# A change to a kernel

A Trainium2 kernel in raw Bass. Each change is traced through the code before it is run; then its result is given, and at the end why.

## The inputs

From the reference program:

~~~python
D_MODEL = 1024
BATCH = 1
SEQ = 256
DEPTH = 1
EPS = 1e-6
ROPE_THETA = 500000.0
Q_BLOCK = 128
MLA_HEADS = 8
MLA_Q_LORA = 256
MLA_KV_LORA = 128
MLA_NOPE = 64
MLA_ROPE = 32
MLA_V = 64
DSA_HEADS = 8
DSA_HEAD_DIM = 64
DSA_ROT = DSA_HEAD_DIM // 4
IDX_HEADS = 8
IDX_DIM = 64
IDX_ROT = IDX_DIM // 4
TOPK_MAX = 256
N_EXPERTS = 32
TOP_K = 4
D_FF = 1024
SWIGLU_LIMIT = 7.0
SWIGLU_ALPHA = 1.702
EXPERT_BLOCK = 256
IN_SPLITS = (MLA_Q_LORA, MLA_KV_LORA, MLA_ROPE,
             DSA_HEADS * DSA_HEAD_DIM, DSA_HEAD_DIM, DSA_HEAD_DIM,
             IDX_HEADS * IDX_DIM, IDX_DIM, IDX_HEADS,
             D_MODEL, D_MODEL)
D_IN = 256 + 128 + 32 + 512 + 64 + 64 + 512 + 64 + 8 + D_MODEL + D_MODEL
kernel_name = 'hybrid_mla_dsa_gated_moe_block'
_drawn_inputs = setup_inputs
def setup_inputs(seed: int = 0) -> dict:
    key = jax.random.key(seed)
    ks = jax.random.split(key, 20)
    f32 = jnp.float32
    L = DEPTH
    def nrm(k, shape, scale):
        return jax.random.normal(k, shape, f32) * scale
    def gain(k, shape):
        return 1.0 + 0.1 * jax.random.normal(k, shape, f32)
    return {
        'x': nrm(ks[0], (BATCH, SEQ, D_MODEL), 1.0),
        'positions': jnp.tile(jnp.arange(SEQ, dtype=jnp.int32)[None, :], (BATCH, 1)),
        'attn_norm_g': gain(ks[1], (L, D_MODEL)),
        'w_in': nrm(ks[2], (L, D_MODEL, D_IN), D_MODEL ** -0.5),
        'mla_q_norm_g': gain(ks[3], (L, MLA_Q_LORA)),
        'mla_w_uq': nrm(ks[4], (L, MLA_Q_LORA, MLA_HEADS * (MLA_NOPE + MLA_ROPE)), MLA_Q_LORA ** -0.5),
        'mla_kv_norm_g': gain(ks[5], (L, MLA_KV_LORA)),
        'mla_w_ukv': nrm(ks[6], (L, MLA_KV_LORA, MLA_HEADS * (MLA_NOPE + MLA_V)), MLA_KV_LORA ** -0.5),
        'w_branch_mla': nrm(ks[7], (L, MLA_HEADS * MLA_V, D_MODEL), (MLA_HEADS * MLA_V) ** -0.5),
        'w_branch_dsa': nrm(ks[8], (L, DSA_HEADS * DSA_HEAD_DIM, D_MODEL), (DSA_HEADS * DSA_HEAD_DIM) ** -0.5),
        'w_out': nrm(ks[9], (L, D_MODEL, D_MODEL), D_MODEL ** -0.5),
        'ffn_norm_g': gain(ks[10], (L, D_MODEL)),
        'router_w': nrm(ks[11], (L, D_MODEL, N_EXPERTS), D_MODEL ** -0.5),
        'router_b': nrm(ks[12], (L, N_EXPERTS), 0.01),
        'w_gate_up': nrm(ks[13], (L, N_EXPERTS, D_MODEL, 2 * D_FF), D_MODEL ** -0.5),
        'b_gate_up': nrm(ks[14], (L, N_EXPERTS, 2 * D_FF), 0.02),
        'w_down': nrm(ks[15], (L, N_EXPERTS, D_FF, D_MODEL), D_FF ** -0.5),
        'b_down': nrm(ks[16], (L, N_EXPERTS, D_MODEL), 0.02),
        'final_norm_g': gain(ks[17], (D_MODEL,)),
    }
def setup_inputs(seed=0):
    import zlib
    import numpy as np
    out = dict(_drawn_inputs(seed))
    spreads = {}
    factors = {'b_gate_up': 5.161, 'b_down': 5.973}
    for name, (base, spread) in spreads.items():
        noise = np.random.default_rng([zlib.crc32(name.encode()), seed]).standard_normal(out[name].shape)
        drawn = base * np.exp(spread * noise) if base else spread * noise
        out[name] = __import__('jax').numpy.asarray(drawn.astype(out[name].dtype))
    for name, factor in factors.items():
        out[name] = (out[name] * factor).astype(out[name].dtype)
    return out
~~~

## The kernel

This version passes the check below. Parts that the changes do not touch are left out, as marked.

~~~python
from contextlib import ExitStack
import numpy as np
import concourse.bass as bass
from concourse import mybir
ALU = mybir.AluOpType
ACT = mybir.ActivationFunctionType
AXX = mybir.AxisListType.X
F32 = mybir.dt.float32
F32R = mybir.dt.float32r
I32 = mybir.dt.int32
P = 128
TOKENS, D = 256, 1024
TT = TOKENS // P
# ... lines 14 to 19 left out
Q_LORA, KV_LORA, NOPE, ROPE, V_DIM = 256, 128, 64, 32, 64
QK = NOPE + ROPE
# ... lines 22 to 29 left out
EXPERTS, EXP_K, FF = 32, 4, 1024
LIMIT, ALPHA = 7.0, 1.702
SLOTS = 64
CHUNKS = TOKENS // SLOTS
TABLE = EXPERTS * (CHUNKS + 1)
KC = D // P
BLK = 512
UNIT = KC * BLK
HALF = BLK // 2
RING = 6
# ... lines 40 to 42 left out
SLOTS_W = 2 * UNITS
HALVED = (0, 1, 4, 5)
PARTS = {7: 2, 8: 2, 9: 4, 10: 4, 11: 4}
ORDER = (6, 7, 1, 8, 2, 3, 4, 9, 10, 5, 0, 11)
Z_UNITS = [[(C_QI, 512)], [(C_KB, 128), (C_KI, HD + HEADS)], [(C_QB, 512)], [(0, C_QB)]]
BATCHES = [(0, (0, 1, 2, 3)), (0, (4, 5, 6, 7)),
           (1, (0, 1)), (1, (2, 3)), (1, (4, 5)), (1, (6, 7))]
# ... lines 50 to 56 stand in the diff
CONST = {"ident": P, "ones": P, "slot": P, "before": P, "causal": P, "invfreq": ROPE // 2}
CONST_AT = {}
for _name, _n in CONST.items():
    CONST_AT[_name] = sum(CONST[k] for k in CONST_AT)
KEPT = CONST_AT["before"]
def constants():
    r = np.arange(P)
    part = {
        "ident": np.eye(P),
        "before": (r[:, None] < r[None, :]),
        "ones": np.ones((P, P)),
        "slot": np.broadcast_to(r[None, :] % SLOTS, (P, P)),
# ... lines 69 to 73 left out
def build(nc, x, positions, attn_norm_g, w_in, mla_q_norm_g, mla_w_uq, mla_kv_norm_g, mla_w_ukv,
# ... lines 75 to 78 left out
    with ctx:
        def sb(name, shape, dt=F32, scope=ctx):
            return scope.enter_context(nc.sbuf_tensor(name, shape, dt))
        def sem(name):
            return ctx.enter_context(nc.semaphore(name))
        cst = sb("cst", [P, KEPT])
        xs = sb("x_res", [P, TT, D])
        bias_gu = sb("bias_gu", [P, EXPERTS, 16])
        stat = sb("stat", [P, 16])
        posc = sb("posc", [P, TT, TABLE])
        gates = sb("gates", [P, TT, TABLE])
        n_items = sb("n_items", [P, 2], I32)
        g_tok = sb("g_tok", [P, 2, 4])
        def fb(name, shape, dt=F32):
            return sb(name, shape, dt, front)
# ... lines 94 to 127 left out
        qmT = x1T_flat[0:QK, :].rearrange("p (h t) -> p h t", h=HEADS)
        bd = fb("bd", [P, D])
        sq = fb("sq", [P, D])
        rstd_row = sq[:, BLK:BLK + TOKENS]
        z_kv = sq[:, 0:TT * 200].rearrange("p (t n) -> p t n", t=TT)
# ... lines 133 to 140 stand in the diff
        g_q = fb("g_q", [P, 2])
        g_kv = fb("g_kv", [P, 1])
        pos_i = fb("pos_i", [P, TT], I32)
        pos_f = fb("pos_f", [P, TT])
        ang = fb("ang", [P, 2, TT, 16])
# ... lines 146 to 153 left out
        rw = fb("rw", [P, KC, EXPERTS])
        rb = fb("rb", [P, EXPERTS])
        front.close()
        raw = sb("raw", [P, SLOTS_W, UNIT])
        gub = sb("gub", [P, 2, BLK])
# ... lines 159 to 166 stand in the diff
        final_g = raw[:, ORDER[0], 0:D]
        B = [ctx.enter_context(nc.psum_tensor(f"bank{i}", [P, BLK], F32)) for i in range(8)]
        ZB, TB, SB, VB = B[0:2], B[2:4], B[4:6], B[6:8]
        TURN = TB + SB
        IDX_BANKS = (SB, TB, SB)
        ACC, GU, PREP, DN = B[0:4], B[4:6], B[6], B[7]
        def const(name, rows=P):
            a = CONST_AT[name]
            if a < KEPT:
                return cst[0:rows, a:a + CONST[name]]
            return cst2[0:rows, a - KEPT:a - KEPT + CONST[name]]
        ident = const("ident")
        x_in = [sem(f"x_in{t}") for t in range(TT)]
        cst_in = sem("cst_in")
        cst2_in = sem("cst2_in")
# ... lines 182 to 187 left out
        bd_in = sem("bd_in")
# ... lines 189 to 193 left out
        dve_step = sem("dve_step")
# ... lines 195 to 259 left out
        lg_ps = sem("lg_ps")
        lg_mx = sem("lg_mx")
        lg_ex = sem("lg_ex")
        sel_ok = sem("sel_ok")
        gate_ok = sem("gate_ok")
# ... lines 265 to 271 stand in the diff
        hot_ok = sem("hot_ok")
        gated_ok = sem("gated_ok")
        gath_ps = sem("gath_ps")
        gath_ev = sem("gath_ev")
        xT_ps = sem("xT_ps")
        xT_ok = sem("xT_ok")
# ... lines 278 to 286 left out
        bias_ok = sem("bias_ok")
# ... lines 288 to 337 left out
        def landed_expert(eng, j, place):
            slot = ORDER[place % SLOTS_W]
            eng.wait_ge(raw_in[slot], 16 * j + (16 * (place // SLOTS_W + 1) + arrived(slot)))
# ... lines 341 to 356 left out
            def step(ins):
                n[0] += 1
                ins.then_inc(signal, 1)
                eng.wait_ge(signal, n[0])
# ... lines 361 to 363 left out
        def _(sp):
            sp.dma_start(xs[:, 0, :], x[0, 0:P, :]).then_inc(x_in[0], 16)
            def load_front(n):
                if n >= RING:
                    used_up(sp, n - RING)
                done = raw_in[n % RING]
# ... lines 370 to 373 left out
                elif n == 1:
                    at = 0
                    for c0, w in Z_UNITS[1]:
                        sp.dma_start(unit3(1, 200)[:, :, at:at + w], w_in_v[:, :, c0:c0 + w]).then_inc(done, 16)
                        at += w
                elif n < 4:
                    c0, w = Z_UNITS[n][0]
                    sp.dma_start(unit3(n, w), w_in_v[:, :, c0:c0 + w]).then_inc(done, 16)
                elif n == U_UP:
                    sp.dma_start(up_kv, w_ukv_v).then_inc(done, 16)
                    sp.dma_start(up_q, w_uq_v).then_inc(done, 16)
                elif n < U_BR:
                    c0 = GATES_AT + (n - U_G) * BLK
                    sp.dma_start(unit3(n), w_in_v[:, :, c0:c0 + BLK]).then_inc(done, 16)
                elif n < U_WO:
                    sp.dma_start(br_w[n - U_BR], w_br_v[n - U_BR]).then_inc(done, 16)
                else:
                    c0 = (n - U_WO) * BLK
                    sp.dma_start(unit3(n), w_out_v[:, :, c0:c0 + BLK]).then_inc(done, 16)
            def load_gate_up(e, u, slot):
                sp.dma_start(raw[:, slot, :], w_gu_v[e, u // 2, :, u % 2 * UNIT:(u % 2 + 1) * UNIT]).then_inc(raw_in[slot], 16)
            def load_down(e, u, slot):
                sp.dma_start(raw[:, slot, :], w_dn_v[e, u]).then_inc(raw_in[slot], 16)
            load_front(0)
            sp.dma_start(xs[:, 1, :], x[0, P:2 * P, :]).then_inc(x_in[1], 16)
            sp.dma_start(cst[:, P:KEPT], consts[:, P:KEPT]).then_inc(rest_in, 16)
            load_front(1)
            for q in range(4):
                sp.dma_start(bgu[q * EXPERTS:(q + 1) * EXPERTS, :], b_gate_up[0, :, q * BLK:(q + 1) * BLK]).then_inc(small_in, 16)
# ... lines 403 to 407 left out
            sp.dma_start(g_tok[:, :, :], ffn_norm_g[0].rearrange("(h p c) -> p h c", h=2, c=4)).then_inc(bd_in, 16)
            for q in range(4):
                sp.dma_start(bd[q * EXPERTS:(q + 1) * EXPERTS, :], b_down[0]).then_inc(bd_in, 16)
# ... lines 411 to 439 left out
            def load_round(j, last, opening=False):
# ... lines 441 to 448 left out
                def load_parts(k, src):
                    sp.wait_ge(used, SLOTS_W * j + (k + 1 - SLOTS_W))
                    n = PARTS.get(k, 1)
                    for c in range(n):
                        at = slice(c * UNIT // n, (c + 1) * UNIT // n)
                        done = part_in[k][c] if c < n - 1 else raw_in[ORDER[k]]
                        sp.dma_start(raw[:, ORDER[k], at], src(at)).then_inc(done, 16)
# ... lines 456 to 470 left out
                if last:
                    for u in range(GU_UNITS):
                        load_parts(4 + u, lambda at: w_gu_v[odd, u // 2, :, u % 2 * UNIT + at.start:u % 2 * UNIT + at.stop])
                    for u in range(DN_UNITS):
                        load_parts(8 + u, lambda at: w_dn_v[even, u, :, at])
                    for u in range(DN_UNITS):
                        load_parts(10 + u, lambda at: w_dn_v[odd, u, :, at])
                else:
                    for u in range(GU_UNITS):
                        if opening and 4 + u in HALVED:
                            load_halves(4 + u, odd, u)
                        else:
                            load(4 + u, load_gate_up, odd, u)
                    for u in range(DN_UNITS):
# ... lines 485 to 493 stand in the diff
            sp.wait_ge(used, SLOTS_W * pairs + (1 - SLOTS_W))
            for n in range(2):
                sp.dma_start(final_g[:, n * BLK:(n + 1) * BLK],
                             final_norm_g[n * BLK:(n + 1) * BLK].partition_broadcast(P)).then_inc(final_in, 16)
            for n in range(2):
                at = slice(n * BLK, (n + 1) * BLK)
                sp.wait_ge(o_ok, n + 1)
                sp.dma_start(out[0, 0:P, at], xs[:, 0, at]).then_inc(out_done, 16)
            sp.wait_ge(o_ok, 3)
            sp.dma_start(out[0, P:2 * P, 0:BLK], xs[:, 1, 0:BLK]).then_inc(out_done, 16)
            sp.wait_ge(out_done, 16 * 2 * TT)
        @block.tensor
        def _(pe):
# ... lines 507 to 510 left out
            def turned(o, src):
                return pe.transpose(o, src, ident)
            def open_clock(n):
                for _ in range(n):
                    pe.matmul(B[6][:, 0:P], work[:, 0, 0:P], work[:, 0, 0:P], start=True, stop=True)
# ... lines 516 to 518 left out
            def turn_x(t):
                pe.wait_ge(x_in[t], 16)
                for c in range(KC):
                    tr = turned(B[2 + 2 * t + c // 4][:, (c % 4) * P:(c % 4 + 1) * P], xs[:, t, c:D:KC])
                    if c % 4 == 3:
                        tr.then_inc(hT_ps, 1)
# ... lines 525 to 574 left out
            def turn_pairs(zq, signal):
                for j in range(4):
                    for t in range(TT):
                        a = (j % 2) * TOKENS + t * P
                        tr = turned(TB[j // 2][:, a:a + P], zq[:, t, j * P:(j + 1) * P])
                    if j % 2:
                        tr.then_inc(signal, 1)
                for t in range(TT):
                    tr = turned(VB[0][:, t * P:(t + 1) * P], kk[:, t, :, :].rearrange("p a d -> p (a d)"))
                tr.then_inc(signal, 1)
# ... lines 585 to 602 left out
            for c in range(4):
                tr = turned(B[7][:, c * P:(c + 1) * P], bgu[:, c:BLK:4])
            tr.then_inc(bgu_ps, 1)
# ... lines 606 to 622 left out
            for c in range(2):
                for t in range(TT):
                    tr = turned(TB[0][:, c * TOKENS + t * P:c * TOKENS + (t + 1) * P],
                                      z_ml[:, t, c:Q_LORA:2])
            tr.then_inc(c_ps, 1)
            for t in range(TT):
                tr = turned(TB[1][:, t * P:(t + 1) * P], z_ml[:, t, Q_LORA:Q_LORA + KV_LORA])
            tr.then_inc(c_ps, 1)
# ... lines 631 to 635 left out
            for t in range(TT):
                at = slice(t * P, (t + 1) * P)
# ... lines 638 to 640 left out
                gemm(SB[1][:, 0:256], lambda c: c_qT[:, c, at], lambda c: up_q[:, c, BLK:768], 2).then_inc(up_ps, 1)
# ... lines 642 to 651 left out
            for j in range(4):
                for i, (src, out_ok) in enumerate(((q_ml, mq_ok), (k_ml, mk_ok))):
                    if j >= 2:
                        pe.wait_ge(out_ok, j - 1)
                    for h in (2 * j, 2 * j + 1):
                        for t in range(TT):
                            a = (h % 2) * TOKENS + t * P
                            tr = turned(TURN[(2 * j + i) % 4][0:QK, a:a + P], src[:, t, h, :])
                    tr.then_inc(mT_ps, 1)
# ... lines 661 to 671 left out
            def turn_probs(b):
# ... lines 673 to 675 left out
                for m in range(4):
                    at = (m % 2) * 2 + m // 2 if b >= 8 else m
                    tr = turned(TB[b % 2][:, at * P:(at + 1) * P], prob[:, b % 2, m * P:(m + 1) * P])
                tr.then_inc(pT_ps, 1)
            def values(b):
                t, heads = BATCHES[b]
                pe.wait_ge(pT_ok, b + 1)
                for kt in range(t + 1):
                    for n, h in enumerate(heads):
                        m = n * (t + 1) + kt
                        half = V_DIM * (h % 2)
# ... lines 687 to 689 left out
            def pair_values(b):
# ... lines 691 to 694 left out
                at = (heads[0] // 2) * P
# ... lines 696 to 745 left out
            def turn_x1(t, chunks, bank):
                pe.wait_ge(x1_ok, 2 * t + chunks[0] // 4 + 1)
                for k, c in enumerate(chunks):
                    tr = turned(bank[:, k * P:(k + 1) * P], xs[:, t, c * P:(c + 1) * P])
                tr.then_inc(x1T_ps, 1)
            def logits(t, chunks=range(KC)):
                for c in chunks:
                    mm = pe.matmul(B[t][:, 0:EXPERTS], x1T[:, c, t * P:(t + 1) * P], rw[:, c, :], start=c == 0, stop=c == KC - 1)
                if KC - 1 in chunks:
                    mm.then_inc(lg_ps, 1)
            def stay_warm(n):
                for _ in range(n):
                    pe.matmul(B[2][:, 0:P], const("ones"), ident, start=True, stop=True)
# ... lines 759 to 761 left out
            turn_x1(0, range(4), B[4])
            turn_x1(0, range(4, 8), B[5])
            project(1, 0, range(4, 8))
            project(1, 1, range(4))
            turn_x1(1, range(4), B[6])
            pe.wait_ge(x1T_ok, 2)
            pe.wait_ge(rw_ok, 1)
            logits(0)
# ... lines 770 to 775 stand in the diff
            pe.wait_ge(x1T_last, 1)
# ... lines 777 to 790 stand in the diff
            def gather():
                for t in range(TT):
                    for half in range(2):
                        mm = pe.matmul(PREP[half * SLOTS:(half + 1) * SLOTS, :], onehot[:, t, :],
                                       xs[:, t, half * BLK:(half + 1) * BLK], start=t == 0, stop=t == TT - 1)
                mm.then_inc(gath_ps, 1)
            def turn_tokens(i):
                pe.wait_ge(gath_ev, i + 1)
                for c in range(4):
                    tr = turned(PREP[:, c * P:(c + 1) * P], ev[:, c:BLK:4])
# ... lines 801 to 811 stand in the diff
                for t in range(TT):
                    for n in range(2):
                        rows = slice((2 * t + n) * EXPERTS, (2 * t + n + 1) * EXPERTS)
# ... lines 815 to 824 stand in the diff
                    tr = turned(PREP[:, t * P:(t + 1) * P], gated[:, t, :])
                tr.then_inc(sc_ps, 1)
            def scatter(i):
                pe.wait_ge(sc_ok, i + 1)
                pe.wait_ge(dn_ev, i + 1)
                for t in range(TT):
                    for half in range(2):
                        rows = slice(half * SLOTS, (half + 1) * SLOTS)
                        mm = pe.matmul(ACC[2 * t + half][:, :], scat[rows, t * P:(t + 1) * P], ev[rows, :],
                                       start=False, stop=True, skip_group_check=True)
                    mm.then_inc(scat_ps, 1)
# ... lines 836 to 845 stand in the diff
                for k in range(2):
                    b, c = u // 2, 2 * (u % 2) + k
                    for pair in range(2):
                        if parted:
                            landed_part(pe, j, place, 2 * k + pair)
                        for half in range(2):
                            at = k * 2 * FF + pair * FF + half * BLK
                            mm = pe.matmul(GU[pair][half * SLOTS:(half + 1) * SLOTS, :], xT[:, c, b, :],
                                           w[:, at:at + BLK], start=u == 0 and k == 0, stop=last and k == 1)
# ... lines 855 to 859 left out
            def down(j, odd, u, parted=False, chunks=range(4)):
# ... lines 861 to 866 left out
                for c in chunks:
                    if parted:
                        landed_part(pe, j, place, c)
                    for half in range(2):
                        at = c * D + half * BLK
# ... lines 872 to 875 left out
            def last_down(j, u, chunks):
# ... lines 877 to 880 left out
                for c in chunks:
                    landed_part(pe, j, place, c)
                    for q, bank in enumerate(GU):
                        for half in range(2):
                            at = c * D + half * BLK + q * HALF
# ... lines 886 to 891 left out
            def last_scatter(i):
                pe.wait_ge(sc_ok, i + 1)
                for q in range(2):
                    pe.wait_ge(dn_ev, i + (q + 1))
                    for t in range(TT):
                        for half in range(2):
                            rows = slice(half * SLOTS, (half + 1) * SLOTS)
                            mm = pe.matmul(ACC[2 * t + half][:, q * HALF:(q + 1) * HALF], scat[rows, t * P:(t + 1) * P],
                                           ev[rows, q * HALF:(q + 1) * HALF], start=False, stop=True, skip_group_check=True)
                        if q == 1:
                            mm.then_inc(scat_ps, 1)
            def turn(i):
                for pair in range(2):
                    pe.wait_ge((glu_ev, lin_ev)[pair], i + 1)
                    for c in range(4):
                        tr = turned(GU[pair][:, c * P:(c + 1) * P], ev_gu[:, pair, c:BLK:4])
                    tr.then_inc(turn_ps, 1)
            def next_tokens(i):
                pe.wait_ge(hot_ok, i + 2)
                if not isinstance(i, int) or i > 1:
                    pe.wait_ge(sc_ok, i - 1)
                gather()
            for u in range(GU_UNITS):
# ... lines 915 to 920 stand in the diff
                gate_up(0, 1, u)
            next_tokens(1)
            down(0, 0, 0)
            turn(1)
            turn_tokens(2)
            down(0, 0, 1)
# ... lines 927 to 932 stand in the diff
                turn_scatter(i - 2)
                gate_up(j, odd, 1)
                scatter(i - 2)
                gate_up(j, odd, 2)
                gate_up(j, odd, 3)
# ... lines 938 to 940 left out
                turn_tokens(i + 1)
                down(j + (odd - 1), 1 - odd, 1)
            with pe.Fori(1, pairs - 1) as j:
                item(j, 0)
                item(j, 1)
            item(pairs - 1, 0)
            items = 2 * pairs
            gate_up(pairs - 1, 1, 0, True)
            turn_scatter(items - 3)
            gate_up(pairs - 1, 1, 1, True)
            scatter(items - 3)
            gate_up(pairs - 1, 1, 2, True)
            gate_up(pairs - 1, 1, 3, True)
# ... lines 954 to 966 left out
        def _(act):
# ... lines 968 to 972 left out
            for t in range(TT):
# ... lines 974 to 976 left out
                act.copy(stat[:, 6:7], stat[:, t:t + 1]).then_inc(x_sq, 1)
                if t == 0:
# ... lines 979 to 981 left out
                    act.dma_start(cst2[:, 0:sum(CONST.values()) - KEPT], consts[:, KEPT:]).then_inc(cst2_in, 16)
                act.wait_ge(x_ms, t + 1)
                act.activation(stat[:, 4 + t:5 + t], stat[:, 2 + t:3 + t], ACT.Sqrt).then_inc(x_rt, 1)
            z_out = [lambda t: z_qi[:, t, :], lambda t: z_kv[:, t, :], lambda t: z_qb[:, t, :], lambda t: z_ml[:, t, :]]
            def z_evac(n):
                w = sum(c for _, c in Z_UNITS[n])
                for t in range(TT):
# ... lines 989 to 991 left out
                    act.activation(z_out[n](t), ZB[t][:, 0:w], ACT.Copy, scale=stat[:, t:t + 1]).then_inc(z_ok, 1)
# ... lines 993 to 997 left out
            for j in range(2):
                act.wait_ge(qi_ps, j + 1)
                act.copy(qT[:, 2 * j:2 * j + 2, :].rearrange("p j t -> p (j t)"), TB[j][:, :]).then_inc(qi_ok, 1)
            act.wait_ge(qi_ps, 3)
            act.copy(kT[:, :], VB[0][:, 0:TOKENS]).then_inc(qi_ok, 1)
            z_evac(3)
            g_n = 0
            def gate_evac():
                nonlocal g_n
                act.wait_ge(g_ps, g_n + 1)
                act.copy(sgT[:, g_n % KC, g_n // KC, :], ZB[g_n % 2][:, 0:TOKENS]).then_inc(g_ok, 1)
# ... lines 1009 to 1016 left out
            for j in range(2):
                act.wait_ge(qd_ps, j + 1)
                act.copy(qT[:, 2 * j:2 * j + 2, :].rearrange("p j t -> p (j t)"), TB[j][:, :]).then_inc(qd_ok, 1)
            act.wait_ge(qd_ps, 3)
            act.copy(kT[:, :], VB[0][:, 0:TOKENS]).then_inc(qd_ok, 1)
# ... lines 1022 to 1026 left out
            act.copy(stat[:, 6:7], stat[:, 10:11]).then_inc(c_sq, 1)
            act.wait_ge(c_ms, 1)
            act.activation(stat[:, 7:11], stat[:, 7:11], ACT.Sqrt).then_inc(c_rt, 1)
# ... lines 1030 to 1033 left out
            for t in range(TT):
                act.wait_ge(up_ps, 2 * t + 1)
                q_flat = q_ml[:, t, :, :].rearrange("p h d -> p (h d)")
                act.activation(q_flat[:, 0:BLK], SB[0][:, :], ACT.Copy, scale=stat[:, 11 + t:12 + t]).then_inc(up_a, 1)
                act.activation(q_flat[:, BLK:768], SB[1][:, 0:256], ACT.Copy, scale=stat[:, 11 + t:12 + t]).then_inc(up_a, 1)
                act.wait_ge(up_ps, 2 * t + 2)
                for j in range(2):
                    src = VB[j][:, :].rearrange("p (h d) -> p h d", h=4)
                    act.activation(k_ml[:, t, 4 * j:4 * j + 4, 0:NOPE], src[:, :, 0:NOPE], ACT.Copy,
                                   scale=stat[:, 13 + t:14 + t]).then_inc(up_a, 1)
            gate_evac()
            for j in range(4):
                act.wait_ge(mT_ps, 2 * j + 1)
                act.copy(qmT[:, 2 * j:2 * j + 2, :].rearrange("p h t -> p (h t)"), TURN[2 * j % 4][0:QK, :]).then_inc(mq_ok, 1)
# ... lines 1048 to 1056 left out
            def out_of(b):
                if b % 6 in (1, 5):
# ... lines 1059 to 1061 left out
                    act.copy(to[:, :, t * P:(t + 1) * P], VB[t][:, :].rearrange("p (j q) -> p j q", j=4)).then_inc(pv_ok, 1)
            exps(0)
            for b in range(12):
# ... lines 1065 to 1073 left out
                act.copy(probT[:, b % 2, :], TB[b % 2][:, :]).then_inc(pT_ok, 1)
# ... lines 1075 to 1078 left out
            def x1T_out(j, t, c0, n, bank):
                act.wait_ge(x1T_ps, j)
                act.copy(x1T[:, c0:c0 + n, t * P:(t + 1) * P], bank[:, 0:n * P].rearrange("p (c t) -> p c t", c=n)).then_inc(x1T_ok, 1)
            def x1_root(t):
                act.wait_ge(f_ms, t + 1)
                act.activation(stat[:, 4 + t:5 + t], stat[:, 2 + t:3 + t], ACT.Sqrt).then_inc(f_rt, 1)
            def x1_square(t, n):
                act.wait_ge(x1_ok, 2 * t + n + 1)
                at = slice(n * BLK, (n + 1) * BLK)
                act.activation(sq[:, at], xs[:, t, at], ACT.Square, scale=D ** -0.5,
                               accum_out=stat[:, 7 + 2 * t + n:8 + 2 * t + n]).then_inc(f_sq, 1)
            x1_square(0, 0)
            x1_square(0, 1)
            x1T_out(1, 0, 0, 4, B[4])
            x1T_out(2, 0, 4, 4, B[5])
            x1_root(0)
            x1_square(1, 0)
            x1T_out(3, 1, 0, 4, B[6])
            x1_square(1, 1)
            x1T_out(5, 1, 6, 2, B[5])
            x1_root(1)
            for t in range(TT):
                act.wait_ge(lg_mx, t + 1)
                act.activation(r_b[:, t, :], lg[:, t, :], ACT.Exp, bias=r_s[:, t, 0:1]).then_inc(lg_ex, 1)
# ... lines 1103 to 1109 stand in the diff
            items = act.value_load(n_items[0:1, 0:1], min_val=EXPERTS - 2, max_val=EXPERTS * CHUNKS - 2) + 2
            def scatter_out(i):
                act.wait_ge(sc_ps, i + 1)
                act.copy(scat, PREP[:, 0:TOKENS]).then_inc(sc_ok, 1)
            def glu_out(i):
# ... lines 1115 to 1117 left out
                act.copy(ev_gu[:, 0, :], GU[0][:, :]).then_inc(glu_ev, 1)
# ... lines 1119 to 1121 left out
            def down_out(down_done):
                act.wait_ge(used, down_done)
                act.copy(ev[:, :], DN[:, :]).then_inc(dn_ev, 1)
            tokens_out(1)
# ... lines 1126 to 1128 left out
            tokens_out(2)
# ... lines 1130 to 1145 left out
            act.copy(ev[:, 0:HALF], GU[0][:, 0:HALF]).then_inc(dn_ev, 1)
            act.wait_ge(used, UNITS * items)
            act.copy(ev[:, HALF:BLK], GU[1][:, 0:HALF]).then_inc(dn_ev, 1)
            def squared(t, n):
                act.activation(raw[:, ORDER[10 + n], t * BLK:(t + 1) * BLK], ACC[2 * t + n][:, :], ACT.Square,
                               scale=D ** -0.5, accum_out=stat[:, 7 + 2 * t + n:8 + 2 * t + n]).then_inc(y_sq, 1)
            def y_root(t, n):
                act.wait_ge(y_half, t + 1)
                act.wait_ge(y_sq, 2 * t + 2)
                act.activation(stat[:, 4 + t:5 + t], stat[:, 7 + 2 * t + n:8 + 2 * t + n], ACT.Sqrt,
                               bias=stat[:, 2 + t:3 + t]).then_inc(y_rt, 1)
# ... lines 1157 to 1167 left out
            act.activation(xs[:, 1, BLK:D], xs[:, 1, BLK:D], ACT.Copy, scale=stat[:, 1:2]).then_inc(o_act, 1)
            act.wait_ge(o_act, 1)
            act.dma_start(out[0, P:2 * P, BLK:D], xs[:, 1, BLK:D]).then_inc(out_done, 16)
        @block.vector
        def _(dve):
# ... lines 1173 to 1186 left out
            dve.memset(stat[:, 14:15], 1.0).then_inc(one_ok, 1)
            dve.wait_ge(g_in_in, 16)
            def hidden(t):
                for k in range(2):
                    dve.wait_ge(hT_ps, 2 * t + k + 1)
                    dve.tensor_tensor(hT[:, 4 * k:4 * k + 4, t * P:(t + 1) * P], B[2 + 2 * t + k][:, :].rearrange("p (c n) -> p c n", c=4),
                                      g_in[:, 4 * k:4 * k + 4].unsqueeze(2).to_broadcast([P, 4, P]), ALU.mult).then_inc(hT_ok, 1)
            def x_rstd(t):
                dve.wait_ge(x_sq, t + 1)
                dve.tensor_scalar(stat[:, 2 + t:3 + t], stat[:, t:t + 1], 1.0 / D, EPS, ALU.mult, ALU.add).then_inc(x_ms, 1)
                dve.wait_ge(x_rt, t + 1)
                dve.reciprocal(stat[:, t:t + 1], stat[:, 4 + t:5 + t]).then_inc(x_rs, 1)
                dve.wait_ge(x_rs, t + 1)
                dve.tensor_scalar(diag[:, t, :], ident, stat[:, t:t + 1], None, ALU.mult).then_inc(diag_ok, 1)
# ... lines 1201 to 1205 left out
            dve.wait_ge(cst2_in, 16)
# ... lines 1207 to 1225 left out
            dve.tensor_copy(rstd_row, B[6][:, 0:TOKENS]).then_inc(row_ok, 1)
# ... lines 1227 to 1235 left out
            for pair in range(2):
                dve.tensor_copy(bias_gu[:, :, 8 * pair:8 * pair + 8].rearrange("p e (c h) -> p e c h", h=2),
                                B[7][:, :].rearrange("p (c r h e) -> p r e c h", r=2, h=2, e=EXPERTS)[:, pair]).then_inc(bgu_ok, 1)
# ... lines 1239 to 1254 left out
            for t in range(TT):
                last = dve.tensor_tensor(score[:, t, t * P:(t + 1) * P], score[:, t, t * P:(t + 1) * P], const("causal"), ALU.add)
# ... lines 1257 to 1282 left out
            dve.tensor_scalar(stat[:, 9:11], stat[:, 9:11], 1.0 / KV_LORA, EPS, ALU.mult, ALU.add).then_inc(c_ms, 1)
# ... lines 1284 to 1290 left out
            dve.reciprocal(stat[:, 11:15], stat[:, 7:11]).then_inc(c_rs, 1)
# ... lines 1292 to 1295 left out
            for t in range(TT):
                dve.wait_ge(up_ps, 2 * t + 2)
                dve.wait_ge(up_a, 4 * t + 4)
                for j in range(2):
                    src = VB[j][:, :].rearrange("p (h d) -> p h d", h=4)
                    dve.tensor_scalar(v_ml[:, t, 4 * j:4 * j + 4, :], src[:, :, NOPE:NOPE + V_DIM],
                                      stat[:, 13 + t:14 + t], None, ALU.mult).then_inc(up_d, 1)
# ... lines 1303 to 1326 left out
            def normalised(b):
# ... lines 1328 to 1332 left out
                dve.tensor_tensor(pr, pr, den[:, b % 2, 0:n].unsqueeze(2).to_broadcast([P, n, w]), ALU.mult).then_inc(p_ok, 1)
# ... lines 1334 to 1342 left out
            for mc in range(KC):
                dve.wait_ge(br_ps, mc + 1)
                dve.wait_ge(sig_ok, mc // 2 + 1)
                sg = sgT[:, mc, :, :].rearrange("p a t -> p (a t)")
                dve.tensor_tensor(sg, sg, SB[mc % 2][:, :], ALU.mult).then_inc(br_ok, 1)
                dve.wait_ge(br_ok, 2 * mc + 1)
                dve.tensor_tensor(mT[:, mc, :], sg[:, 0:TOKENS], sg[:, TOKENS:2 * TOKENS], ALU.add).then_inc(br_ok, 1)
# ... lines 1350 to 1356 stand in the diff
                dve.tensor_tensor(xs[:, t, at], xs[:, t, at], B[2 * t + n][:, :], ALU.add).then_inc(x1_ok, 1)
            def mean(t):
                dve.wait_ge(f_sq, 2 * t + 2)
                dve.tensor_scalar(stat[:, 2 + t:3 + t], stat[:, 7 + 2 * t:8 + 2 * t], stat[:, 8 + 2 * t:9 + 2 * t], EPS,
                                  ALU.add, ALU.add).then_inc(f_ms, 1)
            def root(t):
                dve.wait_ge(f_rt, t + 1)
                step(dve.reciprocal(stat[:, t:t + 1], stat[:, 4 + t:5 + t]))
            def route(t):
                dve.wait_ge(lg_ps, t + 1)
                step(dve.scalar_tensor_tensor(out=lg[:, t, :], in0=B[t][:, 0:EXPERTS],
                                              scalar=stat[:, t:t + 1], in1=rb[:, :], op0=ALU.mult, op1=ALU.add))
                step(dve.max(top8[:, t, :], lg[:, t, :]))
                step(dve.memset(top8[:, t, EXP_K:8], ABSENT))
                dve.tensor_scalar(r_s[:, t, 0:1], top8[:, t, 0:1], -1.0, None, ALU.mult).then_inc(lg_mx, 1)
                step(dve.match_replace(r_a[:, t, :], top8[:, t, :], lg[:, t, :], REMOVED))
                dve.tensor_scalar(sel[:, t, :], r_a[:, t, :], REMOVED, None, ALU.is_equal).then_inc(sel_ok, 1)
            residual(0, 0)
            residual(0, 1)
            mean(0)
            root(0)
            residual(1, 0)
            route(0)
            residual(1, 1)
# ... lines 1381 to 1408 stand in the diff
            dve.wait_ge(gate_ok, 1)
# ... lines 1410 to 1415 stand in the diff
            dve.wait_ge(tot_ps, 1)
            step(dve.tensor_reduce(r_s[:, 0, 0:1], B[4][:, 0:EXPERTS], AXX, ALU.max))
            for c in range(1, CHUNKS):
                last = dve.tensor_scalar(r_s[:, 0, c:c + 1], r_s[:, 0, 0:1], float(SLOTS * c), float(EXPERTS), ALU.is_gt, ALU.mult)
            step(last)
            step(dve.tensor_reduce(r_s[:, 0, 0:1], r_s[:, 0, 1:4], AXX, ALU.add))
            dve.tensor_scalar(n_items[:, 0:1], r_s[:, 0, 0:1], float(EXPERTS - 2), None, ALU.add)
            dve.tensor_scalar(n_items[:, 1:2], r_s[:, 0, 0:1], 0.5, float(EXPERTS // 2 - 2), ALU.mult, ALU.add).then_inc(n_ok, 1)
            dve.wait_ge(n_ok, 1)
            items = dve.value_load(n_items[0:1, 0:1], min_val=EXPERTS - 2, max_val=EXPERTS * CHUNKS - 2) + 2
            def next_tokens(i):
                dve.wait_ge(gath_ps, i + 1)
                pick_tokens(i + 1)
            def tokens_in(i):
                dve.wait_ge(xT_ps, i + 1)
                dve.tensor_tensor(xT[:, :, :, :], PREP[:, :].rearrange("p (c h s) -> p c h s", c=4, h=2),
                                  g_tok[:, :, :].rearrange("p h c -> p c h").unsqueeze(3).to_broadcast([P, 4, 2, SLOTS]),
                                  ALU.mult).then_inc(xT_ok, 1)
            def activate(i, last=False):
                e = i % EXPERTS if isinstance(i, int) else dve.snap(i % EXPERTS)
                def add_bias(pair):
                    dve.wait_ge(turn_ps, 2 * i + (pair + 1))
                    dve.tensor_tensor(gub[:, pair, :].rearrange("p (j s) -> p j s", s=SLOTS),
                                      GU[pair][:, :].rearrange("p (j s) -> p j s", s=SLOTS),
                                      bias_gu[:, bass.ds(e, 1), 8 * pair:8 * pair + 8].rearrange("p a j -> p (a j)")
                                      .unsqueeze(2).to_broadcast([P, 8, SLOTS]), ALU.add).then_inc(bias_ok, 1)
                    dve.wait_ge(bias_ok, 2 * i + (pair + 1))
                dve.wait_ge(used, units_through_gate_up(i))
                dve.tensor_copy(ev_gu[:, 1, :], GU[1][:, :]).then_inc(lin_ev, 1)
                first = isinstance(i, int) and i == 0
                if first:
                    tokens_in(i + 1)
                add_bias(0)
                dve.tensor_scalar(glu, glu, LIMIT, None, ALU.min).then_inc(glu_ok, 1)
                if not first and not last:
                    tokens_in(i + 1)
# ... lines 1452 to 1455 left out
                dve.scalar_tensor_tensor(out=lin, in0=lin, scalar=1.0, in1=glu, op0=ALU.add, op1=ALU.mult).then_inc(prod_ok, 1)
            def last_product(i):
                dve.wait_ge(prod_ok, i + 1)
                dve.wait_ge(sig2_ok, i + 1)
                dve.tensor_tensor(xT[:, :, :, :].rearrange("p c h s -> p (c h s)"), lin, sig, ALU.mult).then_inc(act_ok, 1)
            def product(i):
                dve.wait_ge(prod_ok, i + 1)
                dve.wait_ge(sig2_ok, i + 1)
# ... lines 1464 to 1471 stand in the diff
            next_tokens(1)
            dve.wait_ge(sums_ok, 1)
            for t in range(TT):
                for n in range(2):
                    at = slice(n * BLK, (n + 1) * BLK)
                    dve.tensor_tensor(ACC[2 * t + n][:, :], ACC[2 * t + n][:, :], xs[:, t, at], ALU.add).then_inc(x1_in, 1)
# ... lines 1478 to 1493 left out
            def with_gain(t, n):
                at = slice(n * BLK, (n + 1) * BLK)
                dve.tensor_tensor(xs[:, t, at], ACC[2 * t + n][:, :], final_g[:, at], ALU.mult).then_inc(yg_ok, 1)
            def first_half(t, n):
                dve.wait_ge(y_sq, 2 * t + 1)
                dve.tensor_scalar(stat[:, 2 + t:3 + t], stat[:, 7 + 2 * t + n:8 + 2 * t + n], EPS, None, ALU.add).then_inc(y_half, 1)
            def inverse(t):
                dve.wait_ge(y_rt, t + 1)
                dve.reciprocal(stat[:, t:t + 1], stat[:, 4 + t:5 + t]).then_inc(fin_r, 1)
# ... lines 1503 to 1508 left out
            for n in range(2):
                at = slice(n * BLK, (n + 1) * BLK)
# ... lines 1511 to 1515 left out
            dve.tensor_scalar(xs[:, 1, 0:BLK], xs[:, 1, 0:BLK], stat[:, 1:2], None, ALU.mult).then_inc(o_ok, 1)
# ... lines 1517 to 1570 left out
~~~

## The check

Each version is built for the chip and then run in the instruction-level simulator with its race detector on. The run must end, and the outputs must be finite and agree with the reference within bounds. A version can fail by a data race, a semaphore race, a deadlock, NaN or inf, wrong values, a read of memory that it has not written, or a refusal by the build. The simulator fills memory that was never written with NaN and refuses most reads of bytes that still belong to an earlier tile.

## Change 1, to the kernel above

~~~diff
--- before.py
+++ after.py
@@ -50,7 +50,7 @@
 PAIR_BATCHES = [(0, (0, 2, 4, 6)), (0, (1, 3, 5, 7)),
                 (1, (0, 2)), (1, (1, 3)), (1, (4, 6)), (1, (5, 7))]
 Z_FIRST = (slice(0, 2), slice(2, 4), slice(4, KC))
-WARM = (2, 4, 3, 4)
+WARM = (2, 1, 2, 3)
 GATES_IDX = (2,)
 GATES_ATT = (0, 1, 2, 3, 4, 5, 6, 7, 8, 9, 10)
 GATES_FIRST = (6, 8, 10)
@@ -133,8 +133,7 @@
         gateT = fb("gateT", [P, BLK])
         cst2 = fb("cst2", [P, SLOTS + SLOTS + 2 * P])
         lg, r_a, r_b, gate, pm = (fb(f"route{k}", [P, TT, EXPERTS]) for k in range(5))
-        selx = fb("selx", [P, 1 + TT, EXPERTS])
-        sel = selx[:, 1:1 + TT, :]
+        sel = fb("sel", [P, TT, EXPERTS])
         r_s = fb("r_s", [P, TT, 4])
         g_in = fb("g_in", [P, KC])
         g_ffn = fb("g_ffn", [P, KC])
@@ -159,8 +158,8 @@
         xT = sb("xT", [P, 4, 2, SLOTS])
         ev = sb("ev", [P, BLK])
         actT = sb("actT", [P, 4, 2, SLOTS])
+        gated = sb("gated", [P, TT, P])
         onehot = sb("onehot", [P, TT, SLOTS])
-        gated = sb("gated", [P, TT, P])
         ev_gu = sb("ev_gu", [P, 2, BLK])
         glu, lin, sig = gub[:, 0], gub[:, 1], ev_gu[:, 0]
         scat = gated[:, :, :].rearrange("p t n -> p (t n)")
@@ -265,7 +264,10 @@
         gates_ok = sem("gates_ok")
         pos_ps = sem("pos_ps")
         tot_ps = sem("tot_ps")
-        zero_ok = sem("zero_ok")
+        hot_first = sem("hot_first")
+        gath_half = sem("gath_half")
+        xT_half_ps = sem("xT_half_ps")
+        xT_half = sem("xT_half")
         gT_ps = sem("gT_ps")
         gT_ok = sem("gT_ok")
         n_ok = sem("n_ok")
@@ -485,9 +487,9 @@
                         load(8 + u, load_down, even, u)
                     for u in range(DN_UNITS):
                         load(10 + u, load_gate_up, even_next, u)
+            load_round(1, False, True)
             sp.wait_ge(n_ok, 1)
             pairs = sp.value_load(n_items[0:1, 1:2], min_val=EXPERTS // 2 - 2, max_val=EXPERTS * CHUNKS // 2 - 2) + 2
-            load_round(1, False, True)
             with sp.Fori(2, pairs - 1) as j:
                 load_round(j, False)
             load_round(pairs - 1, True)
@@ -770,6 +772,9 @@
             project(1, 1, range(4, 8))
             pe.wait_ge(x1T_ok, 3)
             logits(1, range(4))
+            pe.wait_ge(cst2_in, 16)
+            pe.wait_ge(sel_ok, 1)
+            pe.matmul(B[4][:, 0:EXPERTS], const("before"), sel[:, 0, :], start=True, stop=True).then_inc(pos_ps, 1)
             turn_x1(1, range(4, 6), B[7])
             turn_x1(1, range(6, 8), B[5])
             stay_warm(WARM[0])
@@ -777,14 +782,21 @@
             logits(1, range(4, 6))
             pe.wait_ge(x1T_ok, 4)
             logits(1, range(6, 8))
+            def gather_first(t):
+                for q, bank in enumerate((PREP, B[0])):
+                    for half in range(2):
+                        at = half * BLK + q * HALF
+                        mm = pe.matmul(bank[half * SLOTS:(half + 1) * SLOTS, 0:HALF], onehot[:, t, :],
+                                       xs[:, t, at:at + HALF], start=t == 0, stop=t == TT - 1)
+                    if t == TT - 1:
+                        mm.then_inc((gath_half, gath_ps)[q], 1)
+            pe.wait_ge(hot_first, 1)
+            gather_first(0)
             stay_warm(WARM[1])
             ones, before = const("ones"), const("before")
-            pe.wait_ge(cst2_in, 16)
-            pe.wait_ge(zero_ok, 1)
             pe.wait_ge(sel_ok, TT)
-            pe.matmul(B[7][:, 0:64], ones, selx[:, 0:2, :].rearrange("p t e -> p (t e)"), start=True, stop=False)
-            pe.matmul(B[7][:, 0:64], before, selx[:, 1:3, :].rearrange("p t e -> p (t e)"), start=False, stop=True)\
-                .then_inc(pos_ps, 1)
+            pe.matmul(B[7][:, 0:EXPERTS], ones, sel[:, 0, :], start=True, stop=False)
+            pe.matmul(B[7][:, 0:EXPERTS], before, sel[:, 1, :], start=False, stop=True).then_inc(pos_ps, 1)
             for t in range(TT):
                 mm = pe.matmul(B[4][:, 0:EXPERTS], ones, sel[:, t, :], start=t == 0, stop=t == TT - 1)
             mm.then_inc(tot_ps, 1)
@@ -801,11 +813,18 @@
                 tr.then_inc(xT_ps, 1)
             stay_warm(WARM[2])
             pe.wait_ge(hot_ok, 1)
-            gather()
+            gather_first(1)
+            pe.wait_ge(gath_ev, 1)
+            for c in range(4):
+                bank = (PREP, DN)[c // 2]
+                tr = turned(bank[:, (c % 2) * P:(c % 2 + 1) * P], ev[:, c:BLK:4])
+                if c % 2:
+                    tr.then_inc((xT_half_ps, xT_ps)[c // 2], 1)
             pe.wait_ge(gates_ok, 1)
             for t in range(TT):
                 tr = turned(B[3][:, t * P:(t + 1) * P], gates[:, t, 0:P])
             tr.then_inc(gT_ps, 1)
+            stay_warm(WARM[3])
             def start_sums():
                 pe.wait_ge(gT_ok, 1)
                 pe.wait_ge(bd_in, 16 * 5)
@@ -815,10 +834,6 @@
                         mm = pe.matmul(ACC[2 * t + n][:, :], gateT[rows, t * P:(t + 1) * P], bd[rows, n * BLK:(n + 1) * BLK],
                                        start=True, stop=True)
                 mm.then_inc(sums_ok, 1)
-            turn_tokens(0)
-            start_sums()
-            pe.wait_ge(n_ok, 1)
-            pairs = pe.value_load(n_items[0:1, 1:2], min_val=EXPERTS // 2 - 2, max_val=EXPERTS * CHUNKS // 2 - 2) + 2
             def turn_scatter(i):
                 pe.wait_ge(gated_ok, i + 1)
                 for t in range(TT):
@@ -836,10 +851,13 @@
             def gate_up(j, odd, u, parted=False):
                 i = 2 * j + odd
                 first = isinstance(i, int) and i == 0
-                if u == 0:
+                if first and u == 0:
+                    pe.wait_ge(xT_half, 1)
+                elif first and u == 1:
+                    pe.wait_ge(xT_ok, 1)
+                elif u == 0:
                     pe.wait_ge(xT_ok, i + 1)
-                    if not first:
-                        pe.wait_ge(bias_ok, 2 * i)
+                    pe.wait_ge(bias_ok, 2 * i)
                 place = u if first else UNITS * odd - DN_UNITS + u
                 w = raw[:, ORDER[place % SLOTS_W], :] if parted else landed_expert(pe, j, place)
                 last = u == GU_UNITS - 1
@@ -915,6 +933,8 @@
                 if u == GU_UNITS - 1:
                     next_tokens(0)
                 gate_up(0, 0, u)
+                if u == 0:
+                    start_sums()
             turn_tokens(1)
             turn(0)
             for u in range(GU_UNITS):
@@ -927,6 +947,8 @@
             for k in HALVED:
                 pe.wait_ge(half_in[k], 16)
             pe.wait_ge(x1_in, 2 * TT)
+            pe.wait_ge(n_ok, 1)
+            pairs = pe.value_load(n_items[0:1, 1:2], min_val=EXPERTS // 2 - 2, max_val=EXPERTS * CHUNKS // 2 - 2) + 2
             def item(j, odd):
                 i = 2 * j + odd
                 gate_up(j, odd, 0)
@@ -1103,7 +1125,10 @@
             def tokens_out(i):
                 act.wait_ge(gath_ps, i + 1)
                 act.copy(ev[:, :], PREP[:, :]).then_inc(gath_ev, 1)
-            tokens_out(0)
+            act.wait_ge(gath_half, 1)
+            act.copy(ev[:, 0:HALF], PREP[:, 0:HALF])
+            act.wait_ge(gath_ps, 1)
+            act.copy(ev[:, HALF:BLK], B[0][:, 0:HALF]).then_inc(gath_ev, 1)
             act.wait_ge(gT_ps, 1)
             act.copy(gateT[:, 0:TOKENS], B[3][:, 0:TOKENS]).then_inc(gT_ok, 1)
             act.wait_ge(n_ok, 1)
@@ -1350,7 +1375,6 @@
             dve.wait_ge(router_in, 16 * (KC + 1))
             dve.tensor_tensor(rw[:, :, :], rw[:, :, :], g_ffn[:, :].unsqueeze(2).to_broadcast([P, KC, EXPERTS]),
                               ALU.mult).then_inc(rw_ok, 1)
-            dve.memset(selx[:, 0, :], 0.0).then_inc(zero_ok, 1)
             def residual(t, n):
                 dve.wait_ge(wo_ps, 2 * t + n + 1)
                 at = slice(n * BLK, (n + 1) * BLK)
@@ -1381,28 +1405,32 @@
             dve.wait_ge(x1T_ps, 4)
             dve.tensor_copy(x1T[:, 4:6, P:2 * P], B[7][:, 0:2 * P].rearrange("p (c t) -> p c t", c=2)).then_inc(x1T_last, 1)
             mean(1)
-            root(1)
-            route(1)
-            def positions_of(c):
-                return dve.tensor_scalar(posc[:, :, c * EXPERTS:(c + 1) * EXPERTS], pm[:, :, :], -1.0 - SLOTS * c, None, ALU.add)
-            dve.wait_ge(sel_ok, TT)
-            dve.wait_ge(pos_ps, 1)
-            step(dve.scalar_tensor_tensor(out=pm[:, :, :], in0=B[7][:, 0:64].rearrange("p (t e) -> p t e", t=TT), scalar=1.0,
-                                          in1=sel, op0=ALU.add, op1=ALU.mult))
-            step(positions_of(0))
+            def positions_of(c, ts=slice(0, TT)):
+                return dve.tensor_scalar(posc[:, ts, c * EXPERTS:(c + 1) * EXPERTS], pm[:, ts, :], -1.0 - SLOTS * c, None, ALU.add)
+            def pick_tile(i, t):
+                return dve.tensor_scalar(onehot[:, t, :], const("slot")[:, 0:SLOTS], posc[:, t, bass.ds(i, 1)],
+                                         stat[:, t:t + 1], ALU.is_equal, ALU.mult)
             def pick_tokens(i):
                 for t in range(TT):
-                    hot = dve.tensor_scalar(onehot[:, t, :], const("slot")[:, 0:SLOTS], posc[:, t, bass.ds(i, 1)],
-                                            stat[:, t:t + 1], ALU.is_equal, ALU.mult)
+                    hot = pick_tile(i, t)
                 hot.then_inc(hot_ok, 1)
+            def first_tokens(t, counts, picked):
+                dve.wait_ge(pos_ps, t + 1)
+                step(dve.scalar_tensor_tensor(out=pm[:, t, :], in0=counts[:, 0:EXPERTS], scalar=1.0, in1=sel[:, t, :],
+                                              op0=ALU.add, op1=ALU.mult))
+                step(positions_of(0, slice(t, t + 1)))
+                pick_tile(0, t).then_inc(picked, 1)
+            root(1)
+            first_tokens(0, B[4], hot_first)
+            route(1)
+            first_tokens(1, B[7], hot_ok)
             def weigh_tokens(i):
                 for t in range(TT):
                     gd = dve.tensor_scalar(gated[:, t, :], const("slot"), posc[:, t, bass.ds(i, 1)],
                                            gates[:, t, bass.ds(i, 1)], ALU.is_equal, ALU.mult)
                 gd.then_inc(gated_ok, 1)
-            pick_tokens(0)
             dve.wait_ge(lg_ex, TT)
-            step(dve.tensor_tensor(r_b[:, :, :], r_b[:, :, :], sel, ALU.mult))
+            step(dve.tensor_tensor(r_b[:, :, :], r_b[:, :, :], sel[:, :, :], ALU.mult))
             step(dve.tensor_reduce(r_s[:, :, 2:3], r_b[:, :, :], AXX, ALU.add))
             step(dve.reciprocal(r_s[:, :, 3:4], r_s[:, :, 2:3]))
             dve.tensor_tensor(gate[:, :, :], r_b[:, :, :], r_s[:, :, 3:4].to_broadcast([P, TT, EXPERTS]), ALU.mult).then_inc(gate_ok, 1)
@@ -1410,6 +1438,12 @@
             dve.tensor_copy(gates[:, :, :].rearrange("p t (c e) -> p t c e", e=EXPERTS),
                             gate[:, :, :].unsqueeze(2).to_broadcast([P, TT, CHUNKS + 1, EXPERTS])).then_inc(gates_ok, 1)
             dve.wait_ge(gates_ok, 1)
+            dve.wait_ge(bd_in, 16 * 5)
+            for k, (bank, done, ok) in enumerate(((PREP, xT_half_ps, xT_half), (DN, xT_ps, xT_ok))):
+                dve.wait_ge(done, 1)
+                dve.tensor_tensor(xT[:, 2 * k:2 * k + 2, :, :], bank[:, 0:HALF].rearrange("p (c h s) -> p c h s", c=2, h=2),
+                                  g_tok[:, :, 2 * k:2 * k + 2].rearrange("p h c -> p c h").unsqueeze(3)
+                                  .to_broadcast([P, 2, 2, SLOTS]), ALU.mult).then_inc(ok, 1)
             for c in range(1, CHUNKS + 1):
                 last = positions_of(c)
             step(last)
@@ -1464,8 +1498,6 @@
                 if not isinstance(i, int) or i > 0:
                     dve.wait_ge(used, units_through_down(i - 1))
                 dve.tensor_tensor(actT[:, :, :, :].rearrange("p c h s -> p (c h s)"), lin, sig, ALU.mult).then_inc(act_ok, 1)
-            dve.wait_ge(bd_in, 16 * 5)
-            tokens_in(0)
             next_tokens(0)
             activate(0)
             product(0)
~~~

### Trace

**Step 1. The hunks in order.**
- `WARM` counts change.
- `selx` (three planes) becomes `sel` (two planes), so later front buffers shift by 128 bytes.
- `gated` and `onehot` swap places.
- `zero_ok` goes. `hot_first`, `gath_half`, `xT_half_ps` and `xT_half` arrive.
- SP: `load_round(1, False, True)` moves ahead of the `n_ok` wait.
- PE: a first position matmul into B[4] follows `sel_ok` 1. `gather_first` uses PREP (B[6]) and B[0]. The second position matmul goes into B[7][:, 0:32].
- PE: token transposes split over PREP and DN (B[7]). `stay_warm(WARM[3])` is added.
- PE: `start_sums` moves after `gate_up(0, 0, 0)`. The `n_ok` wait and `pairs` load move below the first pair.
- PE: `gate_up` gets `xT_half` and `xT_ok` waits for i = 0.
- ACT: the first `tokens_out` becomes two half copies.
- DVE: the zero memset goes. `first_tokens(t, ...)` replaces joint positions. The xT multiply for item 0 moves ahead of positions 1 to 4 and the total.

**Step 2. Can the first position matmul deadlock or hit a busy B[4]?**
PE waits `cst2_in` 16 and `sel_ok` 1. DVE gives `sel_ok` 1 in `route(0)`, which needs `lg_ps` 1 from `logits(0)`, earlier on PE. It also follows `residual(1, 0)`, whose projection is earlier on PE.
B[4] held chunks 0 to 3 of tile 0. ACT copied them out before `x1T_ok` 2, which PE has already awaited. DVE's `first_tokens(0, B[4], hot_first)` waits `pos_ps` 1. Closed.

**Step 3. Does the total overwrite B[4] before DVE has read the positions?**
PE writes totals into B[4] after `pe.wait_ge(sel_ok, TT)`. The second `sel_ok` comes from `route(1)`, after `first_tokens(0, ...)`, whose read is under `step`. `pos_ps` goes 1, then 2, and each wait can be met only by its own increment. Closed.

**Step 4. Are the positions the same numbers?**
Tile 0 formerly got ones·0 + before·sel0 and now gets before·sel0. Tile 1 gets ones·sel0 + before·sel1 in both versions. DVE's `sel` reads are ordered by `pos_ps`, which itself follows `sel_ok`. Both steps on `pm` and `posc` wait before `pick_tile` reads. The arithmetic agrees.

**Step 5. Does `gather_first` keep its accumulation?**
For t = 0, q = 0, the halves write PREP partitions 0-63 and 64-127 with `start`; q = 1 does likewise in B[0]. The Trainium skill's PSUM page says that a starting matmul clears the bits of its bank over the quadrants it writes, so the halves do not clear one another.
Between t = 0 and t = 1, PE touches B[2], B[7] and B[4] only, so nothing clears B[6] or B[0]. B[0]'s old logits were read in `route(0)` before `hot_first`. B[6] was read before `x1T_ok` 3. Closed.

**Step 6. Does ACT read PREP while PE still writes it?**
`gath_half` 1 comes from the last matmul into PREP. PE then writes B[0], another bank. ACT's second copy waits `gath_ps` 1.
The first copy has no increment, but ACT is strict FIFO by the skill, and `gath_ev` sits on the later copy. PE waits `gath_ev` 1 before transposing over PREP and DN. Columns 256q of each half land where the old `gather` put them, so `ev` is unchanged.

**Step 7. Split xT.**
Transposes c = 0, 1 go to PREP and c = 2, 3 to DN. DVE multiplies 256 columns as [2, 2, 64] by `g_tok[:, :, 2k:2k+2]`, rearranged to [P, 2, 2] and broadcast: shapes agree.
`gate_up` uses c = 2·(u % 2) + k. So u = 0 needs c = 0, 1 (`xT_half`) and u = 1 needs c = 2, 3 (`xT_ok` 1). DN's former positions were read before `hot_ok` 1. Good for xT.

**Step 8. What did the moved `n_ok` wait protect?**
Before, PE ran `pe.wait_ge(n_ok, 1)` ahead of every expert matmul. DVE increments `n_ok` after `dve.wait_ge(tot_ps, 1)` and `step(dve.tensor_reduce(r_s[:, 0, 0:1], B[4][:, 0:EXPERTS], AXX, ALU.max))`. That wait therefore also said that the totals in B[4] had been read.

Now follow PE from `tot_ps`: `stay_warm(WARM[2])`, `hot_ok` 1, `gather_first(1)`, `gath_ev` 1, transposes, `gates_ok` 1, transposes into B[3], `stay_warm(WARM[3])`, then `gate_up(0, 0, 0)`. The last waits `xT_half` 1 and the raw slot. Its first matmul targets `GU[pair][half * SLOTS:(half + 1) * SLOTS, :]`. With `GU = B[4:6]`, pair 0 writes B[4], all 512 columns, with `start` at u = 0, k = 0.

DVE on its side: `gates_ok`, `bd_in`, the xT multiply for k = 0 (incrementing `xT_half`), the multiply for k = 1 (incrementing `xT_ok`), four `positions_of` writes, a step, and only then the `tot_ps` wait and the read of B[4].

So the increment that releases PE precedes the B[4] read in DVE's queue. The question is whether any other wait orders them.

**Step 9. Looking for another order.**
- `xT_half` 1 and `gates_ok` 1 are both given before the reduce.
- `gath_ev` 1 comes from ACT, which has not yet waited for `n_ok` at that point.
- `landed_expert(pe, 0, 0)` waits `raw_in` of slot 6. Lines 411 to 439 of SP are left out, so what first gates that load is not seen. SP's printed `n_ok` wait stands after even round 1, so it does not delay the load.
- The new `pe.wait_ge(n_ok, 1)` stands before `item`, after both first items have used B[4].

No printed line closes it. PE's write to B[4][0:64, 0:512] and DVE's read of B[4][:, 0:32] are unordered, in the same bank and quadrants. The Trainium skill's PSUM page says a TensorE write against a VectorE read there raises a collision, with wrong data for the reader. In time PE needs only the first half of xT, while DVE still has another multiply, four position writes and a step to do, so the overwrite is also likely. The new i = 0 arm of `gate_up` waits only for xT.

**Step 10. Remaining places.**
- `start_sums` after `gate_up(0, 0, 0)`: it rewrites B[0] to B[3] with `start`. B[0]'s gathered half was read before `gath_ev` 1, and B[3]'s gates before `gT_ok` 1. DVE waits `sums_ok` before adding. Its later reads of `bd` and `gateT` depend on unseen front offsets and raw guards.
- `gather()` for item 1 rewrites PREP at u = 3, after `xT_ok` 1, so DVE has read it.
- `load_round(1, False, True)` early: j is the integer 1, so its printed `used` thresholds are literals and need no `pairs`.
- The `onehot` swap: the early write falls while PE may still read `rw`. Whether they overlap depends on front lines left out.

**Step 11. Weighing.**
Waits and counts in the new gather and xT chains hold, and no cycle was found. The one printed fault is the lost order on B[4] between `gate_up(0, 0, 0)` and the `tensor_reduce` of the totals. A race detector should meet it on any schedule, because no semaphore chain joins the two. A corrupted item count could follow, but the unordered access comes first. The forecast is a data race on PSUM bank 4.

Verdict before the run: it fails with a data race (chance of passing: 5 in 100).

### Result

The version failed with a data race.

~~~text
PsumBankConflict: PSUM bank conflict (core 0): DVE READ(bank4) and the earlier PE WRITE(bank4) both use PSUM bank 4, partitions 0-31, and nothing orders them: the earlier instruction is PE instruction #581 and engine DVE is only synchronized with PE instructions through #571.
Prior Instruction I-1208 :  PE Matmult out=[dt.float32@bank4_set:[[512, 64], [1, 512]]] in=[dt.float32@raw_set+26624:[[49152, 128], [1, 512]], dt.float32@xT_set+128:[[512, 128], [1, 64]]] start_tensor_calc=False stop_tensor_calc=False tile_size=(128, 64) tile_position=(0, 0) 
Current Instruction I-2708 : DVE TensorReduce wait:S[tot_ps]>=1 out=[dt.float32@r_s_set:[[8, 128], [1, 1]]] in=[dt.float32@bank4_set:[[512, 128], [1, 32]]] op=AluOpType.max axis=AxisListType.X  update:S[dve_step]++1
~~~

## Trying a fix

Steps 8 and 9 found it: PE #581, I-1208, is `gate_up(0, 0, 0)` writing bank 4; DVE I-2708 is the totals' `tensor_reduce`, synchronized only through PE #571. The read must precede `xT_half`, which releases PE; moving it there keeps the late `n_ok` wait.

~~~diff
--- before.py
+++ after.py
@@ -1439,4 +1439,6 @@
                             gate[:, :, :].unsqueeze(2).to_broadcast([P, TT, CHUNKS + 1, EXPERTS])).then_inc(gates_ok, 1)
             dve.wait_ge(gates_ok, 1)
+            dve.wait_ge(tot_ps, 1)
+            step(dve.tensor_reduce(r_s[:, 0, 0:1], B[4][:, 0:EXPERTS], AXX, ALU.max))
             dve.wait_ge(bd_in, 16 * 5)
             for k, (bank, done, ok) in enumerate(((PREP, xT_half_ps, xT_half), (DN, xT_ps, xT_ok))):
@@ -1448,6 +1450,4 @@
                 last = positions_of(c)
             step(last)
-            dve.wait_ge(tot_ps, 1)
-            step(dve.tensor_reduce(r_s[:, 0, 0:1], B[4][:, 0:EXPERTS], AXX, ALU.max))
             for c in range(1, CHUNKS):
                 last = dve.tensor_scalar(r_s[:, 0, c:c + 1], r_s[:, 0, 0:1], float(SLOTS * c), float(EXPERTS), ALU.is_gt, ALU.mult)
~~~

`step` completes the read before `xT_half` rises, and PE awaits `xT_half` before writing B[4]. `tot_ps` is raised before PE waits for `hot_ok`, so no cycle appears. The maximum stays in `r_s[:, 0, 0:1]`; `lg_ex` has already retired ACT's bias reads, and the gate uses columns 2 and 3. The main risk is a fault hidden so far, likely in left-out SP guards for raw slots, if any lie over `pm` or `r_s`, which DVE still reads afterwards. Chance of passing: 80 in 100.

The patched version passed the check.

The run confirms that the race on bank 4 is gone and that no second fault shows in the simulator; the patched version was not run on a chip. The patch cures the fault. It gives up an overlap: both xT multiplies, and with them the first expert matmuls, now follow the totals' reduce. The forecast's worry about raw slots over `pm` or `r_s` was a guess at left-out lines, and no such fault appeared. No hunk was tested alone.

## Why change 1 failed

The deciding rule is from the Trainium skill's PSUM page: TensorE and VectorE may not use one bank over the same quadrant unless something orders them.

Before the change, `pe.wait_ge(n_ok, 1)` ahead of the expert matmuls ordered the totals' read before them.

On a chip the collision could give the reader wrong data, and an early matmul also replaces the totals that set the item count (not run).

The trace in hindsight. Steps 8 and 9 decided it, and both hold.

Step 9 could not see what first gates the slot 6 load. Step 10 left the offsets of `bd`, `gateT`, `onehot` and `rw` to lines left out.

The patched version differs from the failing one only in where the `tot_ps` wait and the reduce stand, and it passed. In the simulator, the split gather, the split xT, the late `start_sums`, the `onehot` swap and the early `load_round` thus show no fault together. Step 10's doubts brought no second fault there.

To carry over. When a wait is moved later on one engine, list every PSUM access of another engine that its increment followed. Then check that some chain of waits still orders each of them before the released matmuls that use the same bank over the same quadrants.
